# A change to a kernel

A Trainium2 kernel in raw Bass for eight cores. Each change is traced through the code before it is run; then its result is given, and at the end why.

## The reference

~~~python
import jax, jax.numpy as jnp
from jax import lax
import numpy as np
D_MODEL = 2048
BATCH = 4
SEQ = 2048
DEPTH = 1
D_MIX = D_MODEL
D_CONV = D_MIX // 2
D_MLSTM = D_MIX - D_CONV
N_MLSTM_HEADS = 4
DV_HEAD = D_MLSTM // N_MLSTM_HEADS
DQK_HEAD = DV_HEAD // 2
D_QK = N_MLSTM_HEADS * DQK_HEAD
CONV_WIDTH = 3
CHUNK = 64
D_FF = 5632
D_PLE = 256
EPS = 1e-6
D_IN_PROJ = 3 * D_CONV + 2 * D_QK + 2 * D_MLSTM + 2 * N_MLSTM_HEADS
kernel_name = "hymba_style_shortconv_mlstm_convffn_ple"
def rmsnorm(x, g):
    xf = x.astype(jnp.float32)
    y = xf * lax.rsqrt(jnp.mean(xf * xf, axis=-1, keepdims=True) + EPS)
    return (y * g.astype(jnp.float32)).astype(x.dtype)
def causal_dwconv3(u, w):
    S = u.shape[1]
    up = jnp.pad(u, ((0, 0), (CONV_WIDTH - 1, 0), (0, 0)))
    y = up[:, 0:S] * w[0]
    for j in range(1, CONV_WIDTH):
        y = y + up[:, j:j + S] * w[j]
    return y
def mlstm_chunkwise(q, k, v, ig, fg):
    Bn, H, S, dk = q.shape
    dv = v.shape[-1]
    nc = S // CHUNK
    def to_chunks(a):
        a = a.astype(jnp.float32).reshape((Bn, H, nc, CHUNK) + a.shape[3:])
        return jnp.moveaxis(a, 2, 0)
    logf = jax.nn.log_sigmoid(fg.astype(jnp.float32))
    logi = ig.astype(jnp.float32)
    xs = (to_chunks(q), to_chunks(k), to_chunks(v), to_chunks(logf), to_chunks(logi))
    causal = jnp.tril(jnp.ones((CHUNK, CHUNK), dtype=bool))
    def step(carry, xs_c):
        C, n, m = carry
        qb, kb, vb, lf, li = xs_c
        b = jnp.cumsum(lf, axis=-1)
        dlog = b[..., :, None] - b[..., None, :] + li[..., None, :]
        dlog = jnp.where(causal, dlog, -jnp.inf)
        inter = b + m[..., None]
        m_t = jnp.maximum(inter, jnp.max(dlog, axis=-1))
        dw = jnp.exp(dlog - m_t[..., None])
        a_inter = jnp.exp(inter - m_t)
        s = jnp.einsum('bhtd,bhsd->bhts', qb, kb) * dw
        num = (a_inter[..., None] * jnp.einsum('bhvd,bhtd->bhtv', C, qb)
               + jnp.einsum('bhts,bhsv->bhtv', s, vb))
        den = a_inter * jnp.einsum('bhd,bhtd->bht', n, qb) + jnp.sum(s, axis=-1)
        den = jnp.maximum(jnp.abs(den), jnp.exp(-m_t))
        h = num / den[..., None]
        b_tot = b[..., -1]
        wlog = b_tot[..., None] - b + li
        m_new = jnp.maximum(b_tot + m, jnp.max(wlog, axis=-1))
        a_prev = jnp.exp(b_tot + m - m_new)
        w = jnp.exp(wlog - m_new[..., None])
        C_new = a_prev[..., None, None] * C + jnp.einsum('bhs,bhsv,bhsd->bhvd', w, vb, kb)
        n_new = a_prev[..., None] * n + jnp.einsum('bhs,bhsd->bhd', w, kb)
        return (C_new, n_new, m_new), h
    init = (jnp.zeros((Bn, H, dv, dk), jnp.float32),
            jnp.zeros((Bn, H, dk), jnp.float32),
            jnp.zeros((Bn, H), jnp.float32))
    _, hs = lax.scan(step, init, xs)
    return jnp.moveaxis(hs, 0, 2).reshape(Bn, H, S, dv)
def hybrid_mixer(h, w_in, b_igate, b_fgate, short_conv_w, mh_norm_g, w_out):
    Bn, S, _ = h.shape
    proj = h @ w_in
    idx = np.cumsum([D_CONV, D_CONV, D_CONV, D_QK, D_QK, D_MLSTM, D_MLSTM, N_MLSTM_HEADS]).tolist()
    gb, gc, u, q, k, v, o, ig, fg = jnp.split(proj, idx, axis=-1)
    y_conv = gb * causal_dwconv3(gc * u, short_conv_w)
    def heads(a, d):
        return a.reshape(Bn, S, N_MLSTM_HEADS, d).transpose(0, 2, 1, 3)
    qh = heads(q, DQK_HEAD) * (DQK_HEAD ** -0.5)
    kh = heads(k, DQK_HEAD)
    vh = heads(v, DV_HEAD)
    igh = (ig.astype(jnp.float32) + b_igate.astype(jnp.float32)).transpose(0, 2, 1)
    fgh = (fg.astype(jnp.float32) + b_fgate.astype(jnp.float32)).transpose(0, 2, 1)
    hm = mlstm_chunkwise(qh, kh, vh, igh, fgh).transpose(0, 2, 1, 3)
    hm = hm * lax.rsqrt(jnp.mean(hm * hm, axis=-1, keepdims=True) + EPS)
    hm = hm.reshape(Bn, S, D_MLSTM) * mh_norm_g.astype(jnp.float32)
    y_m = (jax.nn.sigmoid(o.astype(jnp.float32)) * hm).astype(h.dtype)
    return jnp.concatenate([y_conv, y_m], axis=-1) @ w_out
def conv_ffn(h, w_up, ffn_conv_w, ffn_conv_b, w_down):
    up = causal_dwconv3(h @ w_up, ffn_conv_w) + ffn_conv_b
    g, u = jnp.split(up, 2, axis=-1)
    return (jax.nn.silu(g) * u) @ w_down
def setup_inputs(seed: int = 0) -> dict:
    key = jax.random.key(seed)
    ks = jax.random.split(key, 20)
    f32 = jnp.float32
    nrm = lambda k, shape, s: jax.random.normal(k, shape, f32) * s
    H = N_MLSTM_HEADS
    return {
        "x": nrm(ks[0], (BATCH, SEQ, D_MODEL), 1.0),
        "p": nrm(ks[1], (DEPTH, BATCH, SEQ, D_PLE), 1.0),
        "norm_mix_g": 1.0 + nrm(ks[2], (DEPTH, D_MODEL), 0.1),
        "w_in": nrm(ks[3], (DEPTH, D_MODEL, D_IN_PROJ), D_MODEL ** -0.5),
        "b_igate": nrm(ks[4], (DEPTH, H), 0.1) - 1.0,
        "b_fgate": nrm(ks[5], (DEPTH, H), 0.5) + 3.0,
        "short_conv_w": nrm(ks[6], (DEPTH, CONV_WIDTH, D_CONV), CONV_WIDTH ** -0.5),
        "mh_norm_g": 1.0 + nrm(ks[7], (DEPTH, D_MLSTM), 0.1),
        "w_out": nrm(ks[8], (DEPTH, D_MIX, D_MODEL), D_MIX ** -0.5),
        "norm_ffn_g": 1.0 + nrm(ks[9], (DEPTH, D_MODEL), 0.1),
        "w_up": nrm(ks[10], (DEPTH, D_MODEL, 2 * D_FF), D_MODEL ** -0.5),
        "ffn_conv_w": nrm(ks[11], (DEPTH, CONV_WIDTH, 2 * D_FF), CONV_WIDTH ** -0.5),
        "ffn_conv_b": nrm(ks[12], (DEPTH, 2 * D_FF), 0.01),
        "w_down": nrm(ks[13], (DEPTH, D_FF, D_MODEL), D_FF ** -0.5),
        "norm_ple_g": 1.0 + nrm(ks[14], (DEPTH, D_MODEL), 0.1),
        "w_ple_gate": nrm(ks[15], (DEPTH, D_MODEL, D_MODEL), D_MODEL ** -0.5),
        "w_ple_proj": nrm(ks[16], (DEPTH, D_PLE, D_MODEL), D_PLE ** -0.5),
        "final_norm_g": 1.0 + nrm(ks[17], (D_MODEL,), 0.1),
    }
def reference(x, p, norm_mix_g, w_in, b_igate, b_fgate, short_conv_w, mh_norm_g, w_out,
              norm_ffn_g, w_up, ffn_conv_w, ffn_conv_b, w_down, norm_ple_g, w_ple_gate,
              w_ple_proj, final_norm_g):
    for i in range(DEPTH):
        h = rmsnorm(x, norm_mix_g[i])
        x = x + hybrid_mixer(h, w_in[i], b_igate[i], b_fgate[i], short_conv_w[i],
                             mh_norm_g[i], w_out[i])
        h = rmsnorm(x, norm_ffn_g[i])
        x = x + conv_ffn(h, w_up[i], ffn_conv_w[i], ffn_conv_b[i], w_down[i])
        h = rmsnorm(x, norm_ple_g[i])
        gate = jax.nn.sigmoid((h @ w_ple_gate[i]).astype(jnp.float32)).astype(x.dtype)
        x = x + gate * (p[i] @ w_ple_proj[i])
    return rmsnorm(x, final_norm_g)
~~~

## The kernel

This version passes the check below. Parts that the changes do not touch are left out, as marked.

~~~python
import contextlib
import numpy as np
import concourse.bass as bass
import concourse.mybir as mybir
from concourse.bass_utils import run_bass_kernel_spmd
F32 = mybir.dt.float32
BF16 = mybir.dt.bfloat16
AF = mybir.ActivationFunctionType
ALU = mybir.AluOpType
EPS = 1e-6
NS = 4
N_DMA_SEMS = 8
C_G1, C_G2, C_G3, C_GF = 0, 16, 32, 48
C_SCW = 64
C_FCW = 88
C_FCB = 352
C_BIF = 440
C_GMH = 448
C_TRI = 1472
C_ONE = 1600
C_IDN = 1728
NCST = 1856
class Res:
    __slots__ = ("name", "writer", "readers", "rdma")
    def __init__(self, name):
        self.name = name
        self.writer = None
        self.readers = {}
        self.rdma = []
class Op:
    __slots__ = ("eng", "fn", "deps", "signal", "sem", "val", "is_dma")
    def __init__(self, eng, fn, is_dma):
        self.eng = eng
        self.fn = fn
        self.deps = []
        self.signal = False
        self.sem = None
        self.val = 0
        self.is_dma = is_dma
ENGS = ("pe", "act", "dve", "pool", "sp")
class Prog:
    def __init__(self, nc):
        self.nc = nc
        self.ops = {e: [] for e in ENGS}
    def op(self, eng, fn, reads=(), writes=(), dma=False):
        o = Op(eng, fn, dma)
        deps = []
        for r in reads:
            if r.writer is not None:
                deps.append(r.writer)
        for w in writes:
            if w.writer is not None:
                deps.append(w.writer)
            deps.extend(w.readers.values())
            deps.extend(w.rdma)
        seen = set()
        for d in deps:
            if id(d) in seen or d is o:
                continue
            seen.add(id(d))
            if d.eng == "pe" and eng == "pe" and not d.is_dma:
                continue
            d.signal = True
            o.deps.append(d)
        for r in reads:
            if dma:
                r.rdma.append(o)
            else:
                r.readers[eng] = o
        for w in writes:
            w.writer = o
            w.readers = {}
            w.rdma = []
        self.ops[eng].append(o)
        return o
    def alias(self, new, olds):
        for r in olds:
            for d in ([r.writer] if r.writer is not None else []) + list(r.readers.values()) + r.rdma:
                new.rdma.append(d)
    def emit(self):
        nc = self.nc
        with contextlib.ExitStack() as st:
            esem = {e: st.enter_context(nc.semaphore("s_" + e)) for e in ENGS}
            dsem = {e: [st.enter_context(nc.semaphore("d_%s%d" % (e, i))) for i in range(N_DMA_SEMS)]
# ... lines 85 to 98 left out
            def run(e, eng):
                seen = {}
                nd = 0
                for o in self.ops[e]:
                    waits = {}
                    for d in o.deps:
                        k = id(d.sem)
                        if k not in waits or waits[k][1] < d.val:
                            waits[k] = (d.sem, d.val)
                    if o.is_dma:
                        if nd >= N_DMA_SEMS:
                            k = id(o.sem)
                            v = o.val - 16
                            if k not in waits or waits[k][1] < v:
                                waits[k] = (o.sem, v)
                        nd += 1
# ... lines 115 to 125 left out
            def _(eng):
                run("pe", eng)
            @block.scalar
            def _(eng):
                run("act", eng)
            @block.vector
            def _(eng):
                run("dve", eng)
            @block.gpsimd
            def _(eng):
                run("pool", eng)
            @block.sync
            def _(eng):
                run("sp", eng)
def build_nc(debug=()):
    nc = bass.Bass("TRN2", target_bir_lowering=False)
    dt_in = lambda n, s: nc.dram_tensor(n, s, F32, kind="ExternalInput").ap()
# ... lines 143 to 153 left out
    outT = nc.dram_tensor("outT", [2048, 1024], F32, kind="ExternalOutput").ap()
    dbg_out = {}
    for name, shape in debug:
        dbg_out[name] = nc.dram_tensor("dbg_" + name, list(shape), F32, kind="ExternalOutput").ap()
    kview = lambda w: w.rearrange("(k p) n -> p k n", p=128)
    w_ppv, pTv, outTv = map(kview, (w_pp, pT, outT))
    blk = lambda wb, cb, kc=16: wb[cb].rearrange("p (k n) -> p k n", k=kc)
    slab_off = {}
    _o = 0
# ... lines 163 to 167 left out
    P = Prog(nc)
    sb = nc.alloc_sbuf_tensor
    cst = sb("cst_sb", [128, NCST], F32)
    cbf = sb("cbf", [128, 256], BF16)
    ones_bf = cbf[:, 0:128]
    ident_bf = cbf[:, 128:256]
    wsl = sb("wsl", [128, NS, 4096], BF16)
    hT = sb("hT", [128, 16, 1152], BF16)
    arena = sb("arena", [128, 16416], F32)
    yTt = sb("yT", [128, 16416], BF16)
    NE = 7296
    regE = sb("regE", [128, NE], F32)
    psA = nc.alloc_psum_tensor("psA", [128, 3, 512], F32)
    psB = nc.alloc_psum_tensor("psB", [128, 3, 512], F32)
    psC = nc.alloc_psum_tensor("psC", [128, 512], F32)
    psD = nc.alloc_psum_tensor("psD", [128, 1024], BF16)
# ... lines 184 to 191 left out
    def set_pools(tm, fm):
        pools["tm"] = tm
        pools["fm"] = fm
    Rcst = Res("cst")
    Rcbf = Res("cbf")
    RhT = [Res("hT%d" % k) for k in range(16)]
    ar_bf = arena[:, :].bitcast(BF16)
    slab = [arena[:, 0:4096].rearrange("p (k n) -> p k n", k=16),
            arena[:, 4096:8192].rearrange("p (k n) -> p k n", k=16)]
    Rslab = [Res("slab0"), Res("slab1")]
    slab_p = [arena[:, 2048 * i:2048 * (i + 1)].rearrange("p (k n) -> p k n", k=16) for i in range(4)]
    Rslab_p = [Res("slabp%d" % i) for i in range(4)]
    k_tm = ar_bf[:, 0:4608].rearrange("p (t n) -> p t n", t=9)
    vw = ar_bf[:, 4608:13824].rearrange("p (t h n) -> p t h n", t=9, h=4)
    kT = ar_bf[:, 13824:18432].rearrange("p (h n) -> p h n", h=4)
    qT = ar_bf[:, 18432:23040].rearrange("p (h n) -> p h n", h=4)
    og = ar_bf[:, 23040:32256].rearrange("p (t n) -> p t n", t=9)
    k_tm_p = ar_bf[:, 18432:22016].rearrange("p (t n) -> p t n", t=7)
    vw_p = ar_bf[:, 22016:29184].rearrange("p (t h n) -> p t h n", t=7, h=4)
    RqT = [Res("qT%d" % h) for h in range(4)]
    RkT = [Res("kT%d" % h) for h in range(4)]
    Rk_tm = [Res("k_tm%d" % t) for t in range(9)]
    Rvw = [Res("vw%d" % t) for t in range(9)]
    Rog = [Res("og%d" % t) for t in range(9)]
    Rk_tm_p = [Res("k_tm_p%d" % t) for t in range(7)]
    Rvw_p = [Res("vw_p%d" % t) for t in range(7)]
    resAB = Rk_tm + Rvw + RkT
    resC = RqT + Rog
    resCp = Rk_tm_p + Rvw_p
    xres = arena[:, 0:16416].rearrange("p (k n) -> p k n", k=16)
    Rxres = [Res("xres%d" % k) for k in range(16)]
    yT = yTt[:, :].rearrange("p (k n) -> p k n", k=16)
    RyT = [Res("yT%d" % k) for k in range(16)]
    hTp = yTt[:, 0:16 * 896].rearrange("p (k n) -> p k n", k=16)
    RhTp = [Res("hTp%d" % k) for k in range(16)]
    aT = yTt[:, 0:16 * 1024].rearrange("p (k n) -> p k n", k=16)
    RaT = [Res("aT%d" % k) for k in range(16)]
    ppw = yTt[:, 0:4096].rearrange("p (k n) -> p k n", k=2)
    Rppw = Res("ppw")
    pTb = yTt[:, 4096:6144].rearrange("p (k n) -> p k n", k=2)
    RpTb = Res("pTb")
    e_bf = regE[:, :].bitcast(BF16)
    E32 = regE[:, 0:1024].rearrange("p (h n) -> p h n", h=4)
    Cbf = e_bf[:, 2048:3072].rearrange("p (h n) -> p h n", h=4)
    Sm = e_bf[:, 3072:3584].rearrange("p (h n) -> p h n", h=4)
    ym = e_bf[:, 3584:4608]
    junk = regE[:, 2304:2560]
    so = [2560]
    def small(n):
        v = regE[:, so[0]:so[0] + n]
        so[0] += n
        return v
    class GateSet:
        def __init__(self, T, tag):
            self.T = T
            r3 = lambda v: v.rearrange("p (t n) -> p t n", t=T)
            self.gates = r3(small(8 * T))
            self.etmp = r3(small(4 * T))
            self.nlf = r3(small(4 * T))
            self.arg = r3(small(4 * T))
            self.wp = r3(small(4 * T))
            self.ebt = r3(small(4 * T))
            self.ebs = r3(small(4 * T))
            o = so[0]
            self.wpb = e_bf[:, 2 * o:2 * o + 4 * T].rearrange("p (t n) -> p t n", t=T)
            so[0] += 2 * T
            mk = lambda n: Res(n + tag)
            self.Rgates, self.Retmp, self.Rnlf, self.Rarg = mk("gates"), mk("etmp"), mk("nlf"), mk("arg")
            self.Rwp, self.Rwpb, self.Rebt, self.Rebs = mk("wp"), mk("wpb"), mk("ebt"), mk("ebs")
        def all_res(self):
            return [self.Rgates, self.Retmp, self.Rnlf, self.Rarg, self.Rwp, self.Rwpb, self.Rebt, self.Rebs]
    Gp = GateSet(7, "_p")
    Gx = GateSet(9, "_x")
# ... lines 265 to 269 left out
    Rrs_col = Res("rs_col")
    rs = small(512)
    assert so[0] <= 4100
    RE32 = [Res("E32_%d" % h) for h in range(4)]
# ... lines 274 to 276 left out
    Rsm = {n: Res(n) for n in "d1 d2 d3 rec cc ss t1 t2 lnr rr rowsc".split()}
    Rrs = Res("rs")
    mlstm_small_res = RE32 + RCbf + [RSm, Rym, Rjunk, REn, Rnbf, Rrs] + list(Rsm.values()) + Gp.all_res() + Gx.all_res()
    gcs = [regE[:, 4100:5129], regE[:, 5129:6158]]
# ... lines 281 to 289 left out
    Rupu = [Res("upu0"), Res("upu1")]
    rs2 = regE[:, 4140:5166]
    acc = regE[:, 5166:6192]
    tmpq = regE[:, 6192:7218]
    unr = [acc, tmpq]
    Rrs2 = Res("rs2"); Racc = Res("acc"); Rtmpq = Res("tmpq")
    Runr = [Res("unr0"), Res("unr1")]
    sgt = [regE[:, 0:512], regE[:, 512:1024]]
    ppt = [regE[:, 1024:1536], regE[:, 1536:2048]]
    Rsgt = [Res("sgt0"), Res("sgt1")]
    Rppt = [Res("ppt0"), Res("ppt1")]
    cs = lambda off, n=1: cst[:, off:off + n]
    triM = cst[:, C_TRI:C_TRI + 128]
    onesF = cst[:, C_ONE:C_ONE + 128]
# ... lines 304 to 306 left out
    def wget(i):
        while wstate["issued"] < min(i + NS, len(wq)):
            j = wstate["issued"]
            src, kc, ncol = wq[j]
            dst = wsl[:, j % NS, 0:kc * ncol].rearrange("p (k n) -> p k n", k=kc)
            o = P.op("pool", lambda e, dst=dst, src=src: e.dma_start(out=dst, in_=src),
                     writes=[Rslot[j % NS]], dma=True)
            if j < NS and wstate.get("gate") is not None:
                g = wstate["gate"]
                g.signal = True
                o.deps.append(g)
            wstate["issued"] += 1
        src, kc, ncol = wq[i]
        return wsl[:, i % NS, 0:kc * ncol].rearrange("p (k n) -> p k n", k=kc), Rslot[i % NS]
    tasks = []
    def task(src, kc, ncol, fn):
        tasks.append(("w", (src, kc, ncol), fn))
    def call(fn):
        tasks.append(("c", None, fn))
    def run_tasks():
        for t in tasks:
            if t[0] == "w":
                wq.append(t[1])
        n = 0
        for t in tasks:
            if t[0] == "w":
                slot, rs_ = wget(n)
                n += 1
                t[2](slot, rs_)
            else:
                t[2]()
    def tap(name, ap, reads):
        if name in dbg_out:
            P.op("pool", lambda e: e.dma_start(out=dbg_out[name], in_=ap), reads=reads, writes=[Res("dbg")], dma=True)
    def rstd_from_psum(ps_ap, out_rs, Rps, Rout, div):
        P.op("act", lambda e: e.activation(out=out_rs, in_=ps_ap, func=AF.Ln, bias=EPS, scale=1.0 / div),
             reads=[Rps], writes=[Rout])
        P.op("act", lambda e: e.activation(out=out_rs, in_=out_rs, func=AF.Exp, scale=-0.5),
             reads=[Rout], writes=[Rout])
    def norm_slab(c0, s, n, goff, dst, Rdst, W=256):
        w = min(W, n - s * W)
        if W == 256:
            sl = slab[s % 2][:, :, 0:w]
            Rs = Rslab[s % 2]
        else:
            sl = slab_p[s % 4][:, :, 0:w]
            Rs = Rslab_p[s % 4]
        so_, _w = slab_off[(c0, s)]
        assert _w == w
        o = P.op("sp", lambda e: e.dma_start(out=sl, in_=xsl[:, so_:so_ + 16 * w].rearrange("p (k n) -> p k n", k=16)),
# ... lines 357 to 378 left out
        Rs = Rslab_p[s % 4]
# ... lines 380 to 391 left out
    def prefix_rs():
        P.op("act", lambda e: e.activation(out=rs_col[:, 0:7], in_=psC[:, 64:71], func=AF.Ln, bias=EPS, scale=1.0 / 2048.0),
             reads=[RpsC], writes=[Rrs_col])
        P.op("act", lambda e: e.activation(out=rs_col[:, 0:7], in_=rs_col[:, 0:7], func=AF.Exp, scale=-0.5),
             reads=[Rrs_col], writes=[Rrs_col])
    def sumsq_hook(f, col0, w, first):
        if first:
            P.op("act", lambda e: e.activation(out=acc[:, 0:w], in_=xres[:, f, col0:col0 + w], func=AF.Square),
                 reads=[Rxres[f]], writes=[Racc])
        else:
            P.op("act", lambda e: e.activation(out=tmpq[:, 0:w], in_=xres[:, f, col0:col0 + w], func=AF.Square),
                 reads=[Rxres[f]], writes=[Rtmpq])
            P.op("dve", lambda e: e.tensor_tensor(out=acc[:, 0:w], in0=acc[:, 0:w], in1=tmpq[:, 0:w], op=ALU.add),
                 reads=[Racc, Rtmpq], writes=[Racc])
    def next_bank():
        tm = pools["tm"]
        b = tm[pools["tmi"] % len(tm)]
        pools["tmi"] += 1
        return b
    def next_group():
        fm = pools["fm"]
        g = fm[pools["fmi"] % len(fm)]
        pools["fmi"] += 1
        return g
    def tok_major_proj(slot, Rs, src, Rsrc, tile_list, ncol, evac):
        for t in tile_list:
            ps, Rp = next_bank()
            for k in range(16):
                P.op("pe", lambda e, k=k, t=t, ps=ps: e.matmul(ps[:, 0:ncol], lhsT=src[:, k, t * 128:(t + 1) * 128],
                                                                rhs=slot[:, k, 0:ncol], start=(k == 0), stop=(k == 15)),
                     reads=[Rsrc[k], Rs], writes=[Rp])
            evac(t, ps[:, 0:ncol], Rp)
    def feat_major_proj(slot, Rs, j, src, Rsrc, kc, col_slices, Rsrc_fn=None, k_outer=False):
        ps, Rb = next_group()
        if k_outer:
            order = [(si, k) for k in range(kc) for si in range(len(col_slices))]
        else:
            order = [(si, k) for si in range(len(col_slices)) for k in range(kc)]
        for si, k in order:
            c0, w = col_slices[si]
            rd = [Rs] + (Rsrc_fn(k, si) if Rsrc_fn is not None else [Rsrc[k]])
            P.op("pe", lambda e, k=k, si=si, c0=c0, w=w: e.matmul(
                ps[:, si, 0:w], lhsT=slot[:, k, j * 128:(j + 1) * 128], rhs=src[:, k, c0:c0 + w],
                start=(k == 0), stop=(k == kc - 1)),
                 reads=rd, writes=[Rb[si]])
        return ps, Rb
    def gate_math(G):
        T = G.T
# ... lines 440 to 458 left out
    def if_task(G, src, Rsrc, rsc=None):
        T = G.T
        def consume(slot, Rs):
            for t in range(T):
                for k in range(16):
                    P.op("pe", lambda e, k=k, t=t: e.matmul(psC[:, t * 8:t * 8 + 8], lhsT=src[:, k, t * 128:(t + 1) * 128],
                                                             rhs=slot[:, k, 0:8], start=(k == 0), stop=(k == 15)),
                         reads=[Rsrc[k], Rs], writes=[RpsC])
            pc = psC[:, 0:8 * T].rearrange("p (t n) -> p t n", t=T)
            bias_b = cst[:, C_BIF:C_BIF + 8].unsqueeze(1).broadcast_to([128, T, 8])
            if rsc is None:
                P.op("dve", lambda e: e.tensor_tensor(out=G.gates, in0=pc, in1=bias_b, op=ALU.add),
                     reads=[RpsC, Rcst], writes=[G.Rgates])
            else:
                P.op("dve", lambda e: e.tensor_tensor(out=G.gates, in0=pc, in1=rsc[:, 0:T].unsqueeze(2).broadcast_to([128, T, 8]), op=ALU.mult),
                     reads=[RpsC, Rrs_col], writes=[G.Rgates])
                P.op("dve", lambda e: e.tensor_tensor(out=G.gates, in0=G.gates, in1=bias_b, op=ALU.add),
                     reads=[G.Rgates, Rcst], writes=[G.Rgates])
            gate_math(G)
        task(w_if[:, :].rearrange("p (k n) -> p k n", k=16), 16, 8, consume)
    def v_task(G, src, Rsrc, vwb, Rvwb, h, rsc=None):
        def consume(slot, Rs):
            def evac(t, ps, Rp):
                if rsc is None:
                    P.op("dve", lambda e: e.tensor_scalar(out=vwb[:, t, h, :], in0=ps, scalar1=G.wp[:, t, h:h + 1], scalar2=None,
                                                          op0=ALU.mult), reads=[Rp, G.Rwp], writes=[Rvwb[t]])
                else:
                    P.op("dve", lambda e: e.tensor_scalar(out=vwb[:, t, h, :], in0=ps, scalar1=rsc[:, t:t + 1], scalar2=G.wp[:, t, h:h + 1],
                                                          op0=ALU.mult, op1=ALU.mult), reads=[Rp, G.Rwp, Rrs_col], writes=[Rvwb[t]])
            tok_major_proj(slot, Rs, src, Rsrc, range(G.T), 256, evac)
        task(blk(w_in_b, 16 + h), 16, 256, consume)
    qk_slices = [(0, 384), (384, 384), (768, 384)]
    def k_task(G, src, Rsrc, kb, Rkb, j, with_kT, rsc=None):
        def consume(slot, Rs):
            def evac(t, ps, Rp):
                if rsc is None:
                    P.op("act", lambda e: e.activation(out=kb[:, t, 256 * j:256 * (j + 1)], in_=ps, func=AF.Copy),
                         reads=[Rp], writes=[Rkb[t]])
                else:
                    P.op("act", lambda e: e.activation(out=kb[:, t, 256 * j:256 * (j + 1)], in_=ps, func=AF.Identity, scale=rsc[:, t:t + 1]),
                         reads=[Rp, Rrs_col], writes=[Rkb[t]])
            tok_major_proj(slot, Rs, src, Rsrc, range(G.T), 256, evac)
            if with_kT and j == 1:
                tb = [(psD[:, 0:512], RpsD), (psC[:, :].bitcast(BF16)[:, 0:512], RpsC)]
                for t in range(G.T):
                    pt, Rpt = tb[t % 2]
                    for h in range(4):
                        P.op("pe", lambda e, t=t, h=h, pt=pt: e.transpose(pt[:, h * 128:(h + 1) * 128], kb[:, t, h * 128:(h + 1) * 128], ident_bf),
                             reads=[Rkb[t], Rcbf], writes=[Rpt])
                    P.op("act", lambda e, t=t, pt=pt: e.activation(out=kT[:, :, t * 128:(t + 1) * 128],
                                                                   in_=pt.rearrange("p (h n) -> p h n", h=4), func=AF.Copy),
                         reads=[Rpt], writes=RkT)
        task(blk(w_in_b, 14 + j), 16, 256, consume)
    def q_task(j):
        def consume(slot, Rs):
            for jj in range(2):
                h = 2 * j + jj
                ps, Rb = feat_major_proj(slot, Rs, jj, hT, RhT, 16, qk_slices)
                P.op("act", lambda e, ps=ps, h=h: e.activation(out=qT[:, h, :].rearrange("p (s n) -> p s n", s=3),
                                                                in_=ps[:, :, 0:384], func=AF.Identity, scale=float(128 ** -0.5)),
                     reads=Rb, writes=[RqT[h]])
        task(blk(w_in_b, 12 + j), 16, 256, consume)
    def o_task(j):
        def consume(slot, Rs):
            def evac(t, ps, Rp):
                P.op("act", lambda e: e.activation(out=junk[:, 0:256], in_=ps, func=AF.Sigmoid), reads=[Rp], writes=[Rjunk])
                P.op("dve", lambda e: e.tensor_tensor(out=og[:, t, 256 * j:256 * (j + 1)], in0=junk[:, 0:256],
                                                      in1=cst[:, C_GMH + 256 * j:C_GMH + 256 * (j + 1)], op=ALU.mult),
                     reads=[Rjunk, Rcst], writes=[Rog[t]])
            tok_major_proj(slot, Rs, hT, RhT, range(9), 256, evac)
        task(blk(w_in_b, 20 + j), 16, 256, consume)
# ... lines 530 to 533 left out
    def prev_ebt(G, T):
        if T > 0:
            return G.ebt[:, T - 1, :], G.Rebt
        return Gp.ebt[:, 6, :], Gp.Rebt
    def mlstm_part1(G, T):
# ... lines 539 to 555 left out
        S = Rsm
# ... lines 557 to 618 left out
        ps, Rb = feat_major_proj(slot, Rs, j, hT, RhT, 16, gb_slices if kind == "gb" else cg_slices)
# ... lines 620 to 641 left out
    def conv_task(kind, b, split):
        st = {}
        col = {"gc": 4, "u": 8, "gb": 0}[kind] + b
        def consume(slot, Rs):
            st["slot"], st["Rs"] = slot, Rs
            conv_chunk(kind, b, 0, slot, Rs)
            if not split:
                conv_chunk(kind, b, 1, slot, Rs)
        task(blk(w_in_b, col), 16, 256, consume)
        if split:
            return lambda: conv_chunk(kind, b, 1, st["slot"], st["Rs"])
        return None
    def setup():
        P.op("sp", lambda e: e.dma_start(out=cst[:, :], in_=cst_d[:, :]), writes=[Rcst], dma=True)
        P.op("dve", lambda e: e.tensor_copy(out=cbf[:, 0:128], in_=cst[:, C_ONE:C_ONE + 128]), reads=[Rcst], writes=[Rcbf])
        P.op("dve", lambda e: e.tensor_copy(out=cbf[:, 128:256], in_=cst[:, C_IDN:C_IDN + 128]), reads=[Rcst], writes=[Rcbf])
    call(setup)
    for s in range(7):
        call(lambda s=s: prefix_slab(s))
    call(prefix_rs)
    def ext_norm_alias():
        for r in Rslab:
            P.alias(r, Rslab_p)
# ... lines 665 to 674 left out
    def phase_c_begin():
        for r in resAB:
            P.alias(r, Rslab)
        set_pools(banksB, [(psB, RpsB)])
# ... lines 679 to 682 left out
    for h in range(4):
        call(sweep[1 + h])
        v_task(Gx, hT, RhT, vw, Rvw, h)
    for j in range(2):
        call(sweep[5 + j])
        k_task(Gx, hT, RhT, k_tm, Rk_tm, j, True)
    def phase_d_begin():
        for r in resC:
            P.alias(r, resCp)
        set_pools(banksA + banksB, [(psA, RpsA), (psB, RpsB)])
    call(phase_d_begin)
    for j in range(2):
        q_task(j)
    for j in range(4):
        o_task(j)
    def phase_e_begin():
        for r in conv_res:
            P.alias(r, [Rsqd])
        for r in RyT:
            P.alias(r, RhTp)
        set_pools(banksB, [(psB, RpsB)])
    call(phase_e_begin)
    conv_list = []
    for b in range(4):
        conv_list += [("gc", b), ("u", b), ("gb", b)]
    ci = 0
    for T in range(9):
        call(lambda T=T: mlstm_part1(Gx, T))
        second = conv_task(conv_list[ci][0], conv_list[ci][1], True); ci += 1
        if T < 8:
            call(lambda T=T: mlstm_update(Gx, T, k_tm, Rk_tm, vw, Rvw, True))
        call(lambda T=T: mlstm_transposes(T))
        call(second)
        if T < 3:
            conv_task(conv_list[ci][0], conv_list[ci][1], False); ci += 1
    assert ci == 12
    call(lambda: tap("yT", yTt[:, 0:16416], RyT))
    def xreload():
        set_pools(banksA + banksB, [(psA, RpsA), (psB, RpsB)])
        for k in range(16):
            P.alias(Rxres[k], resAB + resC + Rslab)
        for k4 in range(4):
            P.op("sp", lambda e, k4=k4: e.dma_start(out=xres[:, 4 * k4:4 * k4 + 4, :],
                                                    in_=xr[:, 4104 * k4:4104 * (k4 + 1)].rearrange("p (k n) -> p k n", k=4)),
                 writes=Rxres[4 * k4:4 * k4 + 4], dma=True)
        for r in (Racc, Rtmpq, Rrs2):
            P.alias(r, conv_res + mlstm_small_res)
    call(xreload)
    x_slices = [(342 * s, 342) for s in range(3)]
    own_slices = [(0, 512), (512, 512)]
    three = lambda v: v.rearrange("p (s n) -> p s n", s=3)
    two = lambda v: v.rearrange("p (s n) -> p s n", s=2)
    Rrs2s = [Res("rs2s%d" % si) for si in range(3)]
    Rtl = Res("tbl")
    def table_preload():
        P.op("act", lambda e: e.activation(out=regE[:, 4110:4111], in_=cst[:, C_ONE:C_ONE + 1], func=AF.Ln), reads=[Rcst], writes=[Rtl])
    def pre_scale(f, col0, w, goff):
        P.op("act", lambda e: e.activation(out=hT[:, f, 0:w], in_=xres[:, f, col0:col0 + w], func=AF.Identity, scale=cs(goff + f)),
             reads=[Rxres[f], Rcst], writes=[RhT[f]])
    def sumsq_finish(slices, Rout):
        for si, (s0, w) in enumerate(slices):
            P.op("pe", lambda e, s0=s0, w=w: e.matmul(psC[:, 0:w], lhsT=onesF, rhs=acc[:, s0:s0 + w], start=True, stop=True),
                 reads=[Racc, Rcst], writes=[RpsC])
            rstd_from_psum(psC[:, 0:w], rs2[:, s0:s0 + w], RpsC, Rout[si], 2048.0)
    def wout_task(b):
        def consume(slot, Rs):
            if b == 0:
                table_preload()
            for j in range(2):
                f = 2 * b + j
                ps, Rb = feat_major_proj(slot, Rs, j, yT, RyT, 16, x_slices)
                P.op("dve", lambda e, ps=ps, f=f: e.tensor_tensor(out=three(xres[:, f, :]), in0=ps[:, :, 0:342],
                                                                  in1=three(xres[:, f, :]), op=ALU.add),
                     reads=Rb + [Rxres[f]], writes=[Rxres[f]])
                pre_scale(f, 0, 1026, C_G2)
                sumsq_hook(f, 0, 1026, f == 0)
        task(blk(w_out_b, b), 16, 256, consume)
    for b in range(8):
        wout_task(b)
    def ffn_begin():
        tap("x1", arena[:, 0:16416], Rxres)
        for si in range(3):
            P.alias(Rrs2s[si], [Rrs2])
        for r in RaT:
            P.alias(r, RyT)
        for r in Rupg + Rupu:
            P.alias(r, conv_res + mlstm_small_res)
    call(ffn_begin)
    groups = [(0, 16), (16, 16), (32, 12)]
    ust = {"n": 0}
    def conv_evac(ps, Rb, dst, Rdst, cidx):
        w0, w1, w2 = (cs(C_FCW + 3 * cidx + i) for i in range(3))
        u = unr[ust["n"] % 2]
        Ru = Runr[ust["n"] % 2]
        if ust["n"] == 0:
            sumsq_finish(x_slices, Rrs2s)
            P.alias(Runr[0], [Racc])
            P.alias(Runr[1], [Rtmpq])
        ust["n"] += 1
        P.op("dve", lambda e: e.tensor_tensor(out=three(u), in0=ps[:, :, 0:342], in1=three(rs2), op=ALU.mult),
             reads=Rb + Rrs2s, writes=[Ru])
        P.op("act", lambda e: e.activation(out=dst, in_=u[:, 2:1026], func=AF.Identity, bias=cs(C_FCB + cidx), scale=w2),
             reads=[Ru, Rcst], writes=[Rdst])
        P.op("dve", lambda e: e.scalar_tensor_tensor(out=dst, in0=u[:, 1:1025], scalar=w1, in1=dst, op0=ALU.mult, op1=ALU.add),
             reads=[Ru, Rdst, Rcst], writes=[Rdst])
        P.op("dve", lambda e: e.scalar_tensor_tensor(out=dst, in0=u[:, 0:1024], scalar=w0, in1=dst, op0=ALU.mult, op1=ALU.add),
             reads=[Ru, Rdst, Rcst], writes=[Rdst])
    def ffg_task(jj):
        def consume(slot, Rs):
            for j in range(2):
                c = 2 * jj + j
                ps, Rb = feat_major_proj(slot, Rs, j, hT, RhT, 16, x_slices)
                conv_evac(ps, Rb, upg[j], Rupg[j], c)
                P.op("act", lambda e, j=j: e.activation(out=upg[j], in_=upg[j], func=AF.Silu),
                     reads=[Rupg[j]], writes=[Rupg[j]])
        task(blk(w_up_b, jj), 16, 256, consume)
    def ffu_task(jj, g0):
        def consume(slot, Rs):
            for j in range(2):
                c = 2 * jj + j
                ps, Rb = feat_major_proj(slot, Rs, j, hT, RhT, 16, x_slices)
                conv_evac(ps, Rb, upu[j], Rupu[j], 44 + c)
                P.op("dve", lambda e, j=j, c=c: e.tensor_tensor(out=aT[:, c - g0, :], in0=upg[j], in1=upu[j], op=ALU.mult),
                     reads=[Rupg[j], Rupu[j]], writes=[RaT[c - g0]])
        task(blk(w_up_b, 22 + jj), 16, 256, consume)
    def wdown_task(g0, gn, cb, last):
        def consume(slot, Rs):
            if last and cb == 0:
                table_preload()
                P.alias(Racc, Runr)
                P.alias(Rtmpq, Runr)
            for j in range(2):
                f = 2 * cb + j
                ps, Rb = feat_major_proj(slot, Rs, j, aT, RaT[0:gn], gn, own_slices, k_outer=(cb == 0 and j == 0))
                P.op("dve", lambda e, ps=ps, f=f: e.tensor_tensor(out=two(xres[:, f, 2:1026]), in0=ps[:, 0:2, 0:512],
                                                                  in1=two(xres[:, f, 2:1026]), op=ALU.add),
                     reads=Rb[0:2] + [Rxres[f]], writes=[Rxres[f]])
                if last:
                    pre_scale(f, 2, 1024, C_G3)
                    sumsq_hook(f, 2, 1024, f == 0)
        task(blk(w_down_b, cb, 44)[:, g0:g0 + gn, :], gn, 256, consume)
    for gi, (g0, gn) in enumerate(groups):
        for jj in range(g0 // 2, (g0 + gn) // 2):
            ffg_task(jj)
            ffu_task(jj, g0)
        for cb in range(8):
            wdown_task(g0, gn, cb, gi == len(groups) - 1)
    Rx2 = [[Res("x2_%d_%d" % (f, sl_)) for sl_ in range(2)] for f in range(16)]
    Racc2 = [Res("acc2_0"), Res("acc2_1")]
    Rrs3 = [Res("rs3_0"), Res("rs3_1")]
    Rrsf = [Res("rsf_0"), Res("rsf_1")]
    def ple_begin():
        tap("x2", arena[:, 0:16416], Rxres)
        P.alias(Rppw, RaT)
        P.alias(RpTb, RaT)
        P.op("pool", lambda e: e.dma_start(out=ppw, in_=w_ppv[:, :, :]), writes=[Rppw], dma=True)
        P.op("pool", lambda e: e.dma_start(out=pTb, in_=pTv[:, :, :]), writes=[RpTb], dma=True)
        for r in Rsgt + Rppt:
            P.alias(r, Rupg + Rupu)
        for f in range(16):
            for sl_ in range(2):
                P.alias(Rx2[f][sl_], [Rxres[f]])
        for sl_ in range(2):
            P.alias(Rrs3[sl_], Rrs2s)
    call(ple_begin)
    pairs = [((psA[:, 0, :], RpsA[0]), (psA[:, 1, :], RpsA[1])),
             ((psA[:, 2, :], RpsA[2]), (psB[:, 0, :], RpsB[0])),
             ((psB[:, 1, :], RpsB[1]), (psB[:, 2, :], RpsB[2]))]
    pr = {"i": 0}
    def pg_task(b, s):
        def consume(slot, Rs):
            for j in range(2):
                f = 2 * b + j
                (pg_, Rg), (pp_, Rp) = pairs[pr["i"] % 3]
                bi = pr["i"] % 2
                pr["i"] += 1
                xs = xres[:, f, 2 + 512 * s:2 + 512 * (s + 1)]
                for k in range(16):
                    P.op("pe", lambda e, k=k, pg_=pg_, j=j: e.matmul(pg_[:, 0:512], lhsT=slot[:, k, j * 128:(j + 1) * 128],
                                                                     rhs=hT[:, k, 512 * s:512 * (s + 1)], start=(k == 0), stop=(k == 15)),
                         reads=[Rs, RhT[k]], writes=[Rg])
                for k in range(2):
                    P.op("pe", lambda e, k=k, pp_=pp_, f=f: e.matmul(pp_[:, 0:512], lhsT=ppw[:, k, f * 128:(f + 1) * 128],
                                                                     rhs=pTb[:, k, 512 * s:512 * (s + 1)], start=(k == 0), stop=(k == 1)),
                         reads=[Rppw, RpTb], writes=[Rp])
                if pr["i"] == 1:
                    sumsq_finish(own_slices, Rrs3)
                    for sl_ in range(2):
                        P.alias(Racc2[sl_], [Racc])
                P.op("dve", lambda e, pg_=pg_, bi=bi: e.tensor_tensor(out=sgt[bi], in0=pg_[:, 0:512], in1=rs2[:, 512 * s:512 * (s + 1)], op=ALU.mult),
                     reads=[Rg, Rrs3[s]], writes=[Rsgt[bi]])
                P.op("act", lambda e, bi=bi: e.activation(out=sgt[bi], in_=sgt[bi], func=AF.Sigmoid), reads=[Rsgt[bi]], writes=[Rsgt[bi]])
                P.op("dve", lambda e, pp_=pp_, bi=bi: e.tensor_tensor(out=ppt[bi], in0=pp_[:, 0:512], in1=sgt[bi], op=ALU.mult),
                     reads=[Rp, Rsgt[bi]], writes=[Rppt[bi]])
                P.op("dve", lambda e, bi=bi, xs=xs: e.tensor_tensor(out=xs, in0=xs, in1=ppt[bi], op=ALU.add),
                     reads=[Rppt[bi], Rx2[f][s]], writes=[Rx2[f][s]])
                a_ = acc[:, 512 * s:512 * (s + 1)]
                if f == 0:
                    P.op("act", lambda e, xs=xs, a_=a_: e.activation(out=a_, in_=xs, func=AF.Square), reads=[Rx2[f][s]], writes=[Racc2[s]])
                else:
                    P.op("act", lambda e, xs=xs: e.activation(out=tmpq[:, 0:512], in_=xs, func=AF.Square), reads=[Rx2[f][s]], writes=[Rtmpq])
                    P.op("dve", lambda e, a_=a_: e.tensor_tensor(out=a_, in0=a_, in1=tmpq[:, 0:512], op=ALU.add),
                         reads=[Racc2[s], Rtmpq], writes=[Racc2[s]])
        task(blk(w_pg_b, b), 16, 256, consume)
    def final_rs(s):
        P.op("pe", lambda e: e.matmul(psC[:, 0:512], lhsT=onesF, rhs=acc[:, 512 * s:512 * (s + 1)], start=True, stop=True),
             reads=[Racc2[s], Rcst], writes=[RpsC])
        P.alias(Rrsf[s], [Rrs3[s]])
        rstd_from_psum(psC[:, 0:512], rs2[:, 512 * s:512 * (s + 1)], RpsC, Rrsf[s], 2048.0)
    def final_ops(s, ks):
        for k in ks:
            xs = xres[:, k, 2 + 512 * s:2 + 512 * (s + 1)]
            P.op("dve", lambda e, k=k, xs=xs: e.scalar_tensor_tensor(out=xs, in0=xs, scalar=cs(C_GF + k), in1=rs2[:, 512 * s:512 * (s + 1)],
                                                                      op0=ALU.mult, op1=ALU.mult),
                 reads=[Rx2[k][s], Rrsf[s], Rcst], writes=[Rx2[k][s]])
            P.op("sp", lambda e, k=k, xs=xs: e.dma_start(out=outTv[:, k, 512 * s:512 * (s + 1)], in_=xs),
                 reads=[Rx2[k][s]], writes=[Res("o")], dma=True)
    for b in range(8):
        pg_task(b, 0)
    early = [[], [0, 1], [2, 3], [4, 5], [6, 7], [8, 9], [10, 11, 12], [13, 14, 15]]
    for b in range(8):
        pg_task(b, 1)
        if b == 0:
            call(lambda: final_rs(0))
        call(lambda b=b: final_ops(0, early[b]))
    call(table_preload)
    call(lambda: final_rs(1))
    call(lambda: final_ops(1, range(16)))
    def finish():
        Rfin = Res("fin")
        for o in P.ops["sp"]:
            if o.is_dma:
                Rfin.rdma.append(o)
        P.op("sp", lambda e: e.nop(), writes=[Rfin])
    call(finish)
    run_tasks()
    P.emit()
    return nc
def _consts(norm_mix_g, norm_ffn_g, norm_ple_g, final_norm_g, short_conv_w, ffn_conv_w, ffn_conv_b,
            b_igate, b_fgate, mh_norm_g):
    c = np.zeros((128, NCST), np.float32)
    pc = lambda v: np.ascontiguousarray(np.asarray(v, np.float32).reshape(-1, 128).T)
    c[:, C_G1:C_G1 + 16] = pc(norm_mix_g)
    c[:, C_G2:C_G2 + 16] = pc(norm_ffn_g)
    c[:, C_G3:C_G3 + 16] = pc(norm_ple_g)
    c[:, C_GF:C_GF + 16] = pc(final_norm_g)
    scw = np.asarray(short_conv_w, np.float32).reshape(3, 8, 128)
    c[:, C_SCW:C_SCW + 24] = scw.transpose(2, 1, 0).reshape(128, 24)
    fcw = np.asarray(ffn_conv_w, np.float32).reshape(3, 88, 128)
    c[:, C_FCW:C_FCW + 264] = fcw.transpose(2, 1, 0).reshape(128, 264)
    c[:, C_FCB:C_FCB + 88] = pc(ffn_conv_b)
    c[:, C_BIF:C_BIF + 4] = np.asarray(b_igate, np.float32).reshape(1, 4)
    c[:, C_BIF + 4:C_BIF + 8] = np.asarray(b_fgate, np.float32).reshape(1, 4)
    c[:, C_GMH:C_GMH + 1024] = np.asarray(mh_norm_g, np.float32).reshape(1, 1024)
    c[:, C_TRI:C_TRI + 128] = np.triu(np.ones((128, 128), np.float32))
    c[:, C_ONE:C_ONE + 128] = 1.0
    c[:, C_IDN:C_IDN + 128] = np.eye(128, dtype=np.float32)
    return c
def make_in_maps(x, p, norm_mix_g, w_in, b_igate, b_fgate, short_conv_w, mh_norm_g, w_out,
                 norm_ffn_g, w_up, ffn_conv_w, ffn_conv_b, w_down, norm_ple_g, w_pg, w_pp, final_norm_g):
    x = np.asarray(x, np.float32)
# ... lines 944 to 946 left out
    def blocked(w, nb):
        w = np.asarray(w, np.float32)
        kc = w.shape[0] // 128
        return np.ascontiguousarray(w.reshape(kc, 128, nb, 256).transpose(2, 1, 0, 3)).reshape(nb, 128, kc * 256)
    w_in0 = np.asarray(w_in[0], np.float32)
    shared = {
# ... lines 953 to 962 left out
    for c in range(8):
# ... lines 964 to 972 left out
        for (c0_, n_, W_) in ((0, 896, 128), (896, 1152, 256)):
            for s_ in range((n_ + W_ - 1) // W_):
                w_ = min(W_, n_ - W_ * s_)
                a0 = c0_ + W_ * s_
                parts.append(x4[:, :, a0:a0 + w_].transpose(1, 0, 2).reshape(128, 16 * w_))
        m["xsl"] = np.ascontiguousarray(np.concatenate(parts, axis=1))
        m["xr"] = np.ascontiguousarray(x4[:, :, 1022:2048].transpose(1, 0, 2)).reshape(128, 16 * 1026)
        m["pT"] = pT
        maps.append(m)
    return maps
def kernel(x, p, norm_mix_g, w_in, b_igate, b_fgate, short_conv_w, mh_norm_g, w_out,
           norm_ffn_g, w_up, ffn_conv_w, ffn_conv_b, w_down, norm_ple_g, w_ple_gate,
# ... lines 985 to 991 left out
    for c in range(8):
        b, half = c // 2, c % 2
        out[b, half * 1024:(half + 1) * 1024, :] = res.results[c]["outT"].T
    return out
~~~

## The check

Each version is built for the chip and then run in the instruction-level simulator with its race detector on. The run must end, and the outputs must be finite and agree with the reference within bounds. A version can fail by a data race, a semaphore race, a deadlock, NaN or inf, wrong values, a read of memory that it has not written, or a refusal by the build. The simulator fills memory that was never written with NaN and refuses most reads of bytes that still belong to an earlier tile.

## Change 1, to the kernel above

~~~diff
--- before.py
+++ after.py
@@ -226,9 +226,9 @@
     RhTp = [Res("hTp%d" % k) for k in range(16)]
     aT = yTt[:, 0:16 * 1024].rearrange("p (k n) -> p k n", k=16)
     RaT = [Res("aT%d" % k) for k in range(16)]
-    ppw = yTt[:, 0:4096].rearrange("p (k n) -> p k n", k=2)
+    ppw = yTt[:, 12288:16384].rearrange("p (k n) -> p k n", k=2)
     Rppw = Res("ppw")
-    pTb = yTt[:, 4096:6144].rearrange("p (k n) -> p k n", k=2)
+    pTb = sb("pTb", [128, 2048], BF16)[:, :].rearrange("p (k n) -> p k n", k=2)
     RpTb = Res("pTb")
     e_bf = regE[:, :].bitcast(BF16)
     E32 = regE[:, 0:1024].rearrange("p (h n) -> p h n", h=4)
@@ -805,26 +805,46 @@
                 P.op("dve", lambda e, j=j, c=c: e.tensor_tensor(out=aT[:, c - g0, :], in0=upg[j], in1=upu[j], op=ALU.mult),
                      reads=[Rupg[j], Rupu[j]], writes=[RaT[c - g0]])
         task(blk(w_up_b, 22 + jj), 16, 256, consume)
+    def wdown_evac(f, ps, Rb, last):
+        P.op("dve", lambda e: e.tensor_tensor(out=two(xres[:, f, 2:1026]), in0=ps[:, 0:2, 0:512],
+                                              in1=two(xres[:, f, 2:1026]), op=ALU.add),
+             reads=Rb[0:2] + [Rxres[f]], writes=[Rxres[f]])
+        if last:
+            pre_scale(f, 2, 1024, C_G3)
+            sumsq_hook(f, 2, 1024, f == 0)
     def wdown_task(g0, gn, cb, last):
         def consume(slot, Rs):
             if last and cb == 0:
                 table_preload()
                 P.alias(Racc, Runr)
                 P.alias(Rtmpq, Runr)
-            for j in range(2):
-                f = 2 * cb + j
-                ps, Rb = feat_major_proj(slot, Rs, j, aT, RaT[0:gn], gn, own_slices, k_outer=(cb == 0 and j == 0))
-                P.op("dve", lambda e, ps=ps, f=f: e.tensor_tensor(out=two(xres[:, f, 2:1026]), in0=ps[:, 0:2, 0:512],
-                                                                  in1=two(xres[:, f, 2:1026]), op=ALU.add),
-                     reads=Rb[0:2] + [Rxres[f]], writes=[Rxres[f]])
-                if last:
-                    pre_scale(f, 2, 1024, C_G3)
-                    sumsq_hook(f, 2, 1024, f == 0)
+            if cb == 0:
+                grp = [next_group(), next_group()]
+                for k in range(gn):
+                    for j in range(2):
+                        for si, (c0, w) in enumerate(own_slices):
+                            P.op("pe", lambda e, k=k, j=j, si=si, c0=c0, w=w: e.matmul(
+                                grp[j][0][:, si, 0:w], lhsT=slot[:, k, j * 128:(j + 1) * 128], rhs=aT[:, k, c0:c0 + w],
+                                start=(k == 0), stop=(k == gn - 1)),
+                                 reads=[Rs, RaT[k]], writes=[grp[j][1][si]])
+                for j in range(2):
+                    wdown_evac(j, grp[j][0], grp[j][1], last)
+            else:
+                for j in range(2):
+                    f = 2 * cb + j
+                    ps, Rb = feat_major_proj(slot, Rs, j, aT, RaT[0:gn], gn, own_slices)
+                    wdown_evac(f, ps, Rb, last)
         task(blk(w_down_b, cb, 44)[:, g0:g0 + gn, :], gn, 256, consume)
+    def ple_loads():
+        P.alias(Rppw, RaT[12:16])
+        P.op("pool", lambda e: e.dma_start(out=ppw, in_=w_ppv[:, :, :]), writes=[Rppw], dma=True)
+        P.op("pool", lambda e: e.dma_start(out=pTb, in_=pTv[:, :, :]), writes=[RpTb], dma=True)
     for gi, (g0, gn) in enumerate(groups):
         for jj in range(g0 // 2, (g0 + gn) // 2):
             ffg_task(jj)
             ffu_task(jj, g0)
+        if gi == len(groups) - 1:
+            call(ple_loads)
         for cb in range(8):
             wdown_task(g0, gn, cb, gi == len(groups) - 1)
     Rx2 = [[Res("x2_%d_%d" % (f, sl_)) for sl_ in range(2)] for f in range(16)]
@@ -833,10 +853,6 @@
     Rrsf = [Res("rsf_0"), Res("rsf_1")]
     def ple_begin():
         tap("x2", arena[:, 0:16416], Rxres)
-        P.alias(Rppw, RaT)
-        P.alias(RpTb, RaT)
-        P.op("pool", lambda e: e.dma_start(out=ppw, in_=w_ppv[:, :, :]), writes=[Rppw], dma=True)
-        P.op("pool", lambda e: e.dma_start(out=pTb, in_=pTv[:, :, :]), writes=[RpTb], dma=True)
         for r in Rsgt + Rppt:
             P.alias(r, Rupg + Rupu)
         for f in range(16):
@@ -849,6 +865,25 @@
              ((psA[:, 2, :], RpsA[2]), (psB[:, 0, :], RpsB[0])),
              ((psB[:, 1, :], RpsB[1]), (psB[:, 2, :], RpsB[2]))]
     pr = {"i": 0}
+    tq = [tmpq[:, 0:512], tmpq[:, 512:1024]]
+    Rtq = [Res("tq0"), Res("tq1")]
+    late = []
+    def ple_rest():
+        if not late:
+            return
+        f, s, bi, pp_, Rp = late.pop()
+        xs = xres[:, f, 2 + 512 * s:2 + 512 * (s + 1)]
+        P.op("dve", lambda e: e.tensor_tensor(out=ppt[bi], in0=pp_[:, 0:512], in1=sgt[bi], op=ALU.mult),
+             reads=[Rp, Rsgt[bi]], writes=[Rppt[bi]])
+        P.op("dve", lambda e: e.tensor_tensor(out=xs, in0=xs, in1=ppt[bi], op=ALU.add),
+             reads=[Rppt[bi], Rx2[f][s]], writes=[Rx2[f][s]])
+        a_ = acc[:, 512 * s:512 * (s + 1)]
+        if f == 0:
+            P.op("act", lambda e: e.activation(out=a_, in_=xs, func=AF.Square), reads=[Rx2[f][s]], writes=[Racc2[s]])
+        else:
+            P.op("act", lambda e: e.activation(out=tq[bi], in_=xs, func=AF.Square), reads=[Rx2[f][s]], writes=[Rtq[bi]])
+            P.op("pool", lambda e: e.tensor_tensor(out=a_, in0=a_, in1=tq[bi], op=ALU.add),
+                 reads=[Racc2[s], Rtq[bi]], writes=[Racc2[s]])
     def pg_task(b, s):
         def consume(slot, Rs):
             for j in range(2):
@@ -856,7 +891,6 @@
                 (pg_, Rg), (pp_, Rp) = pairs[pr["i"] % 3]
                 bi = pr["i"] % 2
                 pr["i"] += 1
-                xs = xres[:, f, 2 + 512 * s:2 + 512 * (s + 1)]
                 for k in range(16):
                     P.op("pe", lambda e, k=k, pg_=pg_, j=j: e.matmul(pg_[:, 0:512], lhsT=slot[:, k, j * 128:(j + 1) * 128],
                                                                      rhs=hT[:, k, 512 * s:512 * (s + 1)], start=(k == 0), stop=(k == 15)),
@@ -869,45 +903,49 @@
                     sumsq_finish(own_slices, Rrs3)
                     for sl_ in range(2):
                         P.alias(Racc2[sl_], [Racc])
+                        P.alias(Rtq[sl_], [Rtmpq])
                 P.op("dve", lambda e, pg_=pg_, bi=bi: e.tensor_tensor(out=sgt[bi], in0=pg_[:, 0:512], in1=rs2[:, 512 * s:512 * (s + 1)], op=ALU.mult),
                      reads=[Rg, Rrs3[s]], writes=[Rsgt[bi]])
                 P.op("act", lambda e, bi=bi: e.activation(out=sgt[bi], in_=sgt[bi], func=AF.Sigmoid), reads=[Rsgt[bi]], writes=[Rsgt[bi]])
-                P.op("dve", lambda e, pp_=pp_, bi=bi: e.tensor_tensor(out=ppt[bi], in0=pp_[:, 0:512], in1=sgt[bi], op=ALU.mult),
-                     reads=[Rp, Rsgt[bi]], writes=[Rppt[bi]])
-                P.op("dve", lambda e, bi=bi, xs=xs: e.tensor_tensor(out=xs, in0=xs, in1=ppt[bi], op=ALU.add),
-                     reads=[Rppt[bi], Rx2[f][s]], writes=[Rx2[f][s]])
-                a_ = acc[:, 512 * s:512 * (s + 1)]
-                if f == 0:
-                    P.op("act", lambda e, xs=xs, a_=a_: e.activation(out=a_, in_=xs, func=AF.Square), reads=[Rx2[f][s]], writes=[Racc2[s]])
-                else:
-                    P.op("act", lambda e, xs=xs: e.activation(out=tmpq[:, 0:512], in_=xs, func=AF.Square), reads=[Rx2[f][s]], writes=[Rtmpq])
-                    P.op("dve", lambda e, a_=a_: e.tensor_tensor(out=a_, in0=a_, in1=tmpq[:, 0:512], op=ALU.add),
-                         reads=[Racc2[s], Rtmpq], writes=[Racc2[s]])
+                if pr['i'] == 1:
+                    tap('sg', sgt[0], [Rsgt[0]])
+                    tap('rs', rs2[:, 0:1024], Rrs3)
+                    tap('x2', xres[:, 0, 2:1026], [Rxres[0]])
+                ple_rest()
+                if pr['i']==2:
+                    tap('pp', ppt[0], [Rppt[0]])
+                    tap('x3', xres[:, 0, 2:1026], [Rx2[0][0]])
+                late.append((f, s, bi, pp_, Rp))
         task(blk(w_pg_b, b), 16, 256, consume)
     def final_rs(s):
         P.op("pe", lambda e: e.matmul(psC[:, 0:512], lhsT=onesF, rhs=acc[:, 512 * s:512 * (s + 1)], start=True, stop=True),
              reads=[Racc2[s], Rcst], writes=[RpsC])
         P.alias(Rrsf[s], [Rrs3[s]])
         rstd_from_psum(psC[:, 0:512], rs2[:, 512 * s:512 * (s + 1)], RpsC, Rrsf[s], 2048.0)
-    def final_ops(s, ks):
+    def final_ops(s, ks, pool_ks=()):
         for k in ks:
             xs = xres[:, k, 2 + 512 * s:2 + 512 * (s + 1)]
-            P.op("dve", lambda e, k=k, xs=xs: e.scalar_tensor_tensor(out=xs, in0=xs, scalar=cs(C_GF + k), in1=rs2[:, 512 * s:512 * (s + 1)],
-                                                                      op0=ALU.mult, op1=ALU.mult),
-                 reads=[Rx2[k][s], Rrsf[s], Rcst], writes=[Rx2[k][s]])
+            if k in pool_ks:
+                P.op("pool", lambda e, xs=xs: e.tensor_tensor(out=xs, in0=xs, in1=rs2[:, 512 * s:512 * (s + 1)], op=ALU.mult),
+                     reads=[Rx2[k][s], Rrsf[s]], writes=[Rx2[k][s]])
+                P.op("act", lambda e, k=k, xs=xs: e.activation(out=xs, in_=xs, func=AF.Identity, scale=cs(C_GF + k)),
+                     reads=[Rx2[k][s], Rcst], writes=[Rx2[k][s]])
+            else:
+                P.op("dve", lambda e, k=k, xs=xs: e.scalar_tensor_tensor(out=xs, in0=xs, scalar=cs(C_GF + k), in1=rs2[:, 512 * s:512 * (s + 1)],
+                                                                         op0=ALU.mult, op1=ALU.mult),
+                     reads=[Rx2[k][s], Rrsf[s], Rcst], writes=[Rx2[k][s]])
             P.op("sp", lambda e, k=k, xs=xs: e.dma_start(out=outTv[:, k, 512 * s:512 * (s + 1)], in_=xs),
                  reads=[Rx2[k][s]], writes=[Res("o")], dma=True)
-    for b in range(8):
-        pg_task(b, 0)
     early = [[], [0, 1], [2, 3], [4, 5], [6, 7], [8, 9], [10, 11, 12], [13, 14, 15]]
     for b in range(8):
         pg_task(b, 1)
         if b == 0:
             call(lambda: final_rs(0))
         call(lambda b=b: final_ops(0, early[b]))
+    call(ple_rest)
     call(table_preload)
     call(lambda: final_rs(1))
-    call(lambda: final_ops(1, range(16)))
+    call(lambda: final_ops(1, range(16), (2, 5, 8, 11, 14)))
     def finish():
         Rfin = Res("fin")
         for o in P.ops["sp"]:
~~~

### Trace

1. The diff, in order.
 - `ppw` moves to `yTt[:, 12288:16384]`; `pTb` becomes its own SBUF tensor, [128, 2048] BF16.
 - `wdown_evac` is factored out. For `cb == 0`, `wdown_task` interleaves two output groups over k, using banks 0 and 1 of psA and of psB.
 - `ple_loads` issues the two pool DMAs before the last group's down projection; the loads and aliases leave `ple_begin`.
 - `tq`/`Rtq` split `tmpq` in two. `late`/`ple_rest` defer the second half of each PLE step by one, and the accumulate goes to pool.
 - `pg_task` loses that tail and gains `tap` calls.
 - `final_ops` gains `pool_ks`, a pool multiply followed by an ACT scale.
 - The loop `for b in range(8): pg_task(b, 0)` is removed. `call(ple_rest)` is added before the last `table_preload`.

2. Space. The printed SBUF tensors, in bytes per partition: cst 7424, cbf 512, wsl 32768, hT 36864, arena 65664, yT 32832, regE 29184, which sum to 205248. The new 4096 gives 209344. The Trainium skill's SBUF page puts about 208 KiB as usable, so about 3500 bytes remain. Lines 184 to 191 are left out and could allocate something; nothing printed points to it.

3. Does `ppw` overlap live `aT`? Elements 12288:16384 are `aT` k = 12..15. The last group is `(32, 12)`, and `aT[:, c - g0, :]` reaches index 11, ending at element 12288. The last users of 12..15 are the second group's matmuls. `P.alias(Rppw, RaT[12:16])` executes inside `run_tasks`, after those ops were recorded, so it picks up the DVE writer and the latest PE reader. The DMA writes `Rppw` and therefore waits for both. No overlap with live data is left.

4. `pTb` has no earlier owner, so its DMA needs no wait. `w_pp` and `pT` are read through a pool DMA with a BF16 destination. If the source is F32 this is a cast, which the DMA page allows only from GpSimd, and that is the issuer. The first reader is the pp matmul with `reads=[Rppw, RpTb]`, and `writer` is the DMA in both cases.

5. Can the pool queue block itself? `ple_loads` waits on PE work of the second group. The weights for that work came from `wget` calls placed earlier on pool. No wait points back to a later pool load.

6. Down projection, `cb == 0`. `pools["fm"]` is `[(psA, RpsA), (psB, RpsB)]`, so two `next_group()` calls return different tensors. At k = 0 four matmuls start in psA banks 0 and 1 and psB banks 0 and 1; each bank holds 512 fp32, which is 2 KiB. At k = 7 each accumulates into its own bank, and at k = gn-1 (15 or 11) each stops. Of two groups open in one bank on the same quadrants, both begun with a start, the later start would clear the earlier group's bits, but here each bank has exactly one group. The lambdas bind k, j, si, c0 and w; `grp` and `slot` belong to this call. The evacuation reads `Rb[0:2]`, both written. For j = 0, 1 the f values are 0 and 1, as before.

7. The deferred tail, run by hand. Step i = 1: f = 0, s = 1, bi = 0; `sumsq_finish` runs, `Racc2` and `Rtq` are aliased, sgt[0] is computed, `late` is empty, then it gets (0, 1, 0). Step 2: bi = 1, sgt[1] is computed, and `ple_rest` uses sgt[0] and pair 0. Step 3 writes sgt[0] again; `Rsgt[0]` carries the DVE reader. Pair 0 returns at step 4, and its matmuls wait on its resource. A middle step, i = 9, takes bi = 0 and pair 2 and drains step 8 with bi = 1. The last, step 16, leaves f = 15 in `late`, and `call(ple_rest)` drains it before `final_rs(1)`.

8. Is pool a legal and ordered place for the accumulate? `a_`, `tq[bi]`, `xs` and `rs2` all lie in SBUF, so the PSUM ban does not apply. Successive pool adds share `Racc2[1]`; `Prog.op` skips same-engine deps only for PE, so a wait is recorded. `final_rs(1)` reads `Racc2[1]`, whose writer is the last pool add. The waits themselves come from `emit` and `run`, both partly left out.

9. Pool in `final_ops(1, ...)`, k = 2, 5, 8, 11, 14: pool writes `Rx2[k][1]`, ACT reads and rewrites it, and the SP DMA reads it with ACT as the writer. Each link has a dep. `finish` gathers all SP DMAs.

10. The taps: `tap` emits only when `name in dbg_out`, and `debug=()` is the default. The call in `kernel` is left out; taps would only read.

11. Which calls now produce the s = 0 half of the PLE stage? The remaining loop contains `pg_task(b, 1)` only, for b = 0..7. `late` tuples carry s = 1 every time. So nothing executes `xs = xs + ppt` on `xres[:, f, 2:514]` for any f.

12. What do `final_rs(0)` and `final_ops(0, ...)` then read? `acc[:, 0:512]` still holds the sum of squares from the last down projection's `sumsq_hook`. `Racc2[0]` has writer None, but PE already read the same bytes in `sumsq_finish` with a wait on the DVE writer, and PE runs in order, so this is neither unwritten nor racing. `rs2[:, 0:512]` is overwritten by Ln and Exp under `Rrsf[0]`, aliased to `Rrs3[0]`. At b = 1, `final_ops(0, [0, 1])` scales `xres` of f = 0 and 1; the last, b = 7, handles 13, 14, 15. `Rx2[k][0]` holds the aliased deps of `Rxres[k]`, so the write waits for the DVE add and the ACT readers.

13. The stored value for the first 512 tokens of each core is therefore rmsnorm(x2)·g, without `gate * (p @ w_ple_proj)`. The missing term: `w_ple_proj` has scale 256^-0.5 and p unit variance, so the projection has rms near 1, with a gate around 0.5. Against a residual of order one that is tens of percent, on half of all tokens. It is finite, since every input to it is written.

14. Weighing. The early `ppw` load, the four-bank interleave and the pool accumulate each close on a printed dependency. Space is tight but fits by the printed tensors. The removed `pg_task(b, 0)` loop is certain on every schedule: half of the output columns lack the PLE term. The forecast is a run that ends with finite values which disagree with the reference.

Verdict before the run: it gives wrong values (chance of passing: 3 in 100).

### Result

The version gave wrong values.

~~~text
output 0 (4, 2048, 2048): relative error 2.544e-01 (under 2e-2 is asked for); farthest at (0, 1522, 18): 0.6176538467407227 for -2.544576406478882
~~~

## Trying a fix

Step 11 found this fault. The farthest element, token 1522, is column 498 of the second half, so it lies in the s = 0 slice. The relative error 2.544e-01 fits the missing PLE term. The repair must call `pg_task(b, 0)` for every b before the s = 1 loop.

~~~diff
--- before.py
+++ after.py
@@ -937,4 +937,6 @@
             P.op("sp", lambda e, k=k, xs=xs: e.dma_start(out=outTv[:, k, 512 * s:512 * (s + 1)], in_=xs),
                  reads=[Rx2[k][s]], writes=[Res("o")], dma=True)
+    for b in range(8):
+        pg_task(b, 0)
     early = [[], [0, 1], [2, 3], [4, 5], [6, 7], [8, 9], [10, 11, 12], [13, 14, 15]]
     for b in range(8):
~~~

All 32 PLE steps run again. The tail of step 16, f = 15 with s = 0, is drained in step 17, before `final_rs(0)` is recorded after step 18. The last tail is drained by `call(ple_rest)`. The new risk is that the deferred tail and the pool adds now also serve s = 0, but each sgt, pair and tq reuse carries a recorded dependency. The SBUF total is unchanged, so a pass is expected. Chance of passing: 95 in 100.

The patched version passed the check.

The run confirms that the restored loop cures the fault, and that the deferred tail and the pool adds, now serving both halves, pass the simulator; the patched version was not run on a chip. The patch adds no order beyond that of the restored work, and gives up no part of the new structure. The printed code shows no other place to mend.

## Why change 1 failed

The deciding rule comes from the reference and the code: every output column must receive the PLE term before the final norm. Before the change, the two loops over `pg_task(b, 0)` and `pg_task(b, 1)` covered both halves. The recorded dependencies order only the ops that were issued, so they cannot show a missing one. A chip would execute the same instruction list and store the same wrong half.

The trace in hindsight. The forecast was right. Step 11 decided it by asking which calls still produce the s = 0 half; steps 12 and 13 followed the stale sum and the missing term to the stored values, and these three steps hold. The recount agrees: 205248 + 4096 = 209344 bytes, about 3500 under the limit of about 208 KiB; `aT` index 11 ends at element 12288; trip 9 takes pair 2 with bi = 0. The patched version keeps the relocated `ppw`, the separate `pTb`, the four-bank interleave and the pool work, so the simulator accepts what steps 2 to 9 weighed. Steps 2, 4, 8 and 10 leaned partly on left-out lines.

To carry over. When a change restructures a loop body into a deferred tail, list every (b, s) pair that the task list still issues and match it to the columns that `final_ops` stores; a half with no producer can still be finite and free of races.
